# A change to a kernel

A Trainium2 kernel in raw Bass. Each change is traced through the code before it is run; then its result is given, and at the end why.

## The inputs

From the reference program:

~~~python
D_MODEL = 2048
BATCH = 1
SEQ = 256
DEPTH = 1
GRID_W = 64
CTX_LEN = 256
D_FF = 5632
N_MOD = 9
EPS = 1e-6
HG_WIDTH = D_MODEL // 2
HG_HEADS = 8
HG_DK = HG_WIDTH // HG_HEADS
HG_DV = HG_WIDTH // HG_HEADS
CHUNK = 64
HY_WIDTH = D_MODEL - HG_WIDTH
FILT_EMB = 33
FILT_ORDER = 64
DECAY_TARGET = 1e-2
DECAY_FAST_PCT = 0.3
DECAY_SLOW_PCT = 1.5
COL_Q = 3 * HG_WIDTH
COL_G = 4 * HG_WIDTH
COL_HY = 5 * HG_WIDTH
IN_COLS = 5 * HG_WIDTH + 3 * HY_WIDTH
kernel_name = 'hybrid_hgrn2_hyena_macaron_dit'
F32 = jnp.float32
_drawn_inputs = setup_inputs
def setup_inputs(seed: int = 0) -> dict:
    key = jax.random.key(seed)
    ks = iter(jax.random.split(key, 40))
    def nrm(shape, scale):
        return jax.random.normal(next(ks), shape, F32) * scale
    def gain(shape):
        return 1.0 + nrm(shape, 0.02)
    return {
        'x': nrm((BATCH, SEQ, D_MODEL), 1.0),
        'c': nrm((BATCH, D_MODEL), 1.0),
        'ctx': nrm((BATCH, CTX_LEN, D_MODEL), 1.0),
        'c_ctx': nrm((D_MODEL,), 1.0),
        'ada_w': nrm((DEPTH, D_MODEL, N_MOD * D_MODEL), D_MODEL ** -0.5),
        'ada_b': nrm((DEPTH, N_MOD * D_MODEL), 0.02),
        'norm_ffn1': gain((DEPTH, D_MODEL)),
        'ffn1_w1': nrm((DEPTH, D_MODEL, D_FF), D_MODEL ** -0.5),
        'ffn1_w3': nrm((DEPTH, D_MODEL, D_FF), D_MODEL ** -0.5),
        'ffn1_w2': nrm((DEPTH, D_FF, D_MODEL), D_FF ** -0.5),
        'norm_mix': gain((DEPTH, D_MODEL)),
        'w_in': nrm((DEPTH, D_MODEL, IN_COLS), D_MODEL ** -0.5),
        'hg_lb_logits': nrm((2, DEPTH + 1, HG_WIDTH), 0.5),
        'hg_norm': gain((DEPTH, HG_WIDTH)),
        'hy_conv_w': nrm((DEPTH, 3, 3 * HY_WIDTH), 3 ** -0.5),
        'hy_conv_b': nrm((DEPTH, 3 * HY_WIDTH), 0.02),
        'filt_w1': nrm((DEPTH, FILT_EMB, FILT_ORDER), FILT_EMB ** -0.5),
        'filt_b1': nrm((DEPTH, FILT_ORDER), 0.1),
        'filt_w2': nrm((DEPTH, FILT_ORDER, FILT_ORDER), FILT_ORDER ** -0.5),
        'filt_b2': nrm((DEPTH, FILT_ORDER), 0.1),
        'filt_w3': nrm((DEPTH, FILT_ORDER, FILT_ORDER), FILT_ORDER ** -0.5),
        'filt_b3': nrm((DEPTH, FILT_ORDER), 0.1),
        'filt_freq': 1.0 + nrm((DEPTH, FILT_ORDER), 0.1),
        'filt_w_out': nrm((DEPTH, FILT_ORDER, 4 * HY_WIDTH), FILT_ORDER ** -0.5),
        'hy_d': nrm((DEPTH, 2, HY_WIDTH), 0.1),
        'w_out': nrm((DEPTH, D_MODEL, D_MODEL), D_MODEL ** -0.5),
        'norm_ffn2': gain((DEPTH, D_MODEL)),
        'ffn2_w1': nrm((DEPTH, D_MODEL, D_FF), D_MODEL ** -0.5),
        'ffn2_w3': nrm((DEPTH, D_MODEL, D_FF), D_MODEL ** -0.5),
        'ffn2_w2': nrm((DEPTH, D_FF, D_MODEL), D_FF ** -0.5),
        'final_norm': gain((D_MODEL,)),
    }
def setup_inputs(seed=0):
    import zlib
    import numpy as np
    out = dict(_drawn_inputs(seed))
    spreads = {}
    factors = {'ctx': 3.244,
     'norm_ffn1': 5.679,
     'norm_mix': 4.281,
     'hg_norm': 22.471,
     'hy_conv_b': 64.0,
     'filt_b1': 4.866,
     'filt_b2': 3.637,
     'filt_b3': 4.102,
     'filt_freq': 8.0,
     'norm_ffn2': 22.208,
     'final_norm': 7.88}
    for name, (base, spread) in spreads.items():
        noise = np.random.default_rng([zlib.crc32(name.encode()), seed]).standard_normal(out[name].shape)
        drawn = base * np.exp(spread * noise) if base else spread * noise
        out[name] = __import__('jax').numpy.asarray(drawn.astype(out[name].dtype))
    for name, factor in factors.items():
        out[name] = (out[name] * factor).astype(out[name].dtype)
    return out
~~~

## The kernel

This version passes the check below. Parts that the changes do not touch are left out, as marked.

~~~python
from contextlib import ExitStack
import numpy as np
import concourse.bass as bass
from concourse import mybir
F32 = mybir.dt.float32
F32R = mybir.dt.float32r
I32 = mybir.dt.int32
ACT = mybir.ActivationFunctionType
ALU = mybir.AluOpType
P = 128
D = 2048
KB = D // P
SEQ = 256
CTX = 256
TB = SEQ // P
FF = 5632
CHUNK = 256
N_CHUNK = FF // CHUNK
N_MOD = 9
# ... lines 20 to 27 left out
FILT_ORDER = 64
LEVELS = 8
UNIT = 1024
RING = 4
# ... lines 32 to 34 left out
U_CTX = U_FFN1 + 12 * N_CHUNK
U_HG = U_CTX + 12 * PAIRS
U_HY = U_HG + 20 * PAIRS
U_OUT = U_HY + 12 * PAIRS
# ... lines 39 to 48 stand in the diff
    n2 = 2 * SEQ
    t = np.arange(SEQ, dtype=np.float64)
# ... lines 51 to 83 left out
    def __init__(self, base, it=0, per=0):
        self.base, self.it, self.per = base, it, per
    def slot(self, j):
        return j % RING
# ... lines 88 to 92 left out
def build(nc, i, out):
    with ExitStack() as life:
        def sem(name):
            return life.enter_context(nc.semaphore(name))
        def sb(name, shape, dt=F32, scope=life):
            return scope.enter_context(nc.sbuf_tensor(name, shape, dt))
# ... lines 99 to 105 left out
        ones_1 = sb("ones_1", [P, P])
        rows = [sb(f"rows{n}", [P, P]) for n in range(3)]
        cols = [sb(f"cols{n}", [P, P]) for n in range(3)]
        mods = sb("mods", [P, N_MOD, KB, 2])
        silu_c = sb("silu_c", [P, KB, 2])
        scale_a = sb("scale_a", [P, 3, KB, 2])
        gate = sb("gate", [P, 3, KB, 2])
# ... lines 113 to 115 left out
        lbe = sb("lbe", [P, 2, 2, HEADS])
        lbt = sb("lbt", [P, 2, HEADS])
# ... lines 118 to 128 stand in the diff
        first = ExitStack()
        dft = sb("dft", [P, T_COLS], scope=first)
        emb = sb("emb", [FILT_EMB, SEQ], scope=first)
        window = sb("window", [P, TB, HY], scope=first)
# ... lines 133 to 135 left out
        fout = sb("fout", [FILT_ORDER, 2, 512], scope=first)
        hyd_row = sb("hyd_row", [1, 512], scope=first)
        hid = [sb(f"hid{n}", [FILT_ORDER, SEQ], scope=first) for n in range(3)]
# ... lines 139 to 144 left out
        tabs = sb("tabs", [P, TB, 2, 512], scope=first)
        l1inv = sb("l1inv", [P, 512], scope=first)
        tsum = sb("tsum", [P, TB, 512], scope=first)
        tdif = sb("tdif", [P, TB, 512], scope=first)
# ... lines 149 to 223 left out
        bank = [life.enter_context(nc.psum_tensor(f"bank{n}", [P, 512], F32)) for n in range(8)]
        spec_dram = nc.dram_tensor("spec_spill", [2, P, 6, HY], F32, kind="Internal").ap()
        raw_in = [sem(f"raw_in{s}") for s in range(RING)]
        hi_done = sem("hi_done")
# ... lines 228 to 234 stand in the diff
        y_in = sem("y_in")
        tab_in = sem("tab_in")
# ... lines 237 to 248 left out
        fs_in = sem("fs_in")
        fs_taps_pe = sem("fs_taps_pe")
        fs_taps = sem("fs_taps")
        fs_abs = sem("fs_abs")
        fs_l1 = sem("fs_l1")
        fs_inv = sem("fs_inv")
        fs_norm = sem("fs_norm")
        fs_spec = sem("fs_spec")
        fs_out = sem("fs_out")
        fs_dma = sem("fs_dma")
# ... lines 259 to 262 left out
            return {n: sem(f"{tag}_{n}") for n in ("sq", "sum", "mean", "root", "rstd", "xn", "hi", "lo")}
        n1, nctx, nx, n2, nf = [norm_sems(t) for t in ("n1", "nc", "nx", "n2", "nf")]
        mod_done = sem("mod_done")
        def ffn_sems(tag):
            return {n: sem(f"{tag}_{n}") for n in ("silu", "gmul", "ghi", "glo", "bdone", "bfree")}
        fa, fb_ = ffn_sems("ffn1"), ffn_sems("ffn2")
# ... lines 269 to 275 left out
        ms = chain_sems("wout", ("hi", "lo", "res"))
# ... lines 277 to 283 left out
        def col_src(w, kg, c0):
            return w[kg * 4 * P:(kg + 1) * 4 * P, bass.ds(c0, 256)].rearrange("(k p) c -> p k c", p=P)
# ... lines 286 to 298 left out
        def three_pass(o, slot, c0, hi, lo, start, stop):
            nc.tensor.matmul(o, w_hi[slot][:, c0:c0 + P], hi, start=start, stop=False, skip_group_check=True)
            nc.tensor.matmul(o, w_hi[slot][:, c0:c0 + P], lo, start=False, stop=False, skip_group_check=True)
            return nc.tensor.matmul(o, w_lo[slot][:, c0:c0 + P], hi, start=False, stop=stop, skip_group_check=True)
        def col_unit(pe, un, j, kg, outs2, hi, lo, shared):
            pe.wait_ge(lo_done, un.number(j) + 1)
            for k in range(4):
                kb = 4 * kg + k
                for b in range(2):
                    last = three_pass(outs2[b], un.slot(j), k * 256 + b * P, hi(kb), lo(kb),
                                      kb == 0 and (b == 0 or not shared), kb == KB - 1)
            last.then_inc(w_used, 1)
# ... lines 311 to 323 left out
                    nc.vector.tensor_copy(sq_sum[:, 0:ntok], sq[0][:, 0:ntok]).then_inc(s["sum"], 1)
# ... lines 325 to 333 left out
        def modulate_dve(ve, s, which, src, lo, tcs):
# ... lines 335 to 346 left out
            for kb in range(KB):
# ... lines 348 to 355 left out
                ins.then_inc(s["lo"], 1)
        def modulate_act(ac, s, which, hi, tcs):
            shift = (0, 3, 6)[which]
            for kb in range(KB):
                ac.wait_ge(s["xn"], kb + 1)
                for t in range(len(tcs)):
                    ins = nc.scalar.activation(hi(t, kb), xn[kb % 2][:, t * 256:(t + 1) * 256], ACT.Identity,
                                               bias=mods[:, shift, kb, tcs[t]:tcs[t] + 1])
                ins.then_inc(s["hi"], 1)
        n1["hi_ap"] = lambda t, kb: h1_hi[:, t, kb, :]
        nctx["hi_ap"] = lambda t, kb: hc_hi[:, kb, :]
        nx["hi_ap"] = lambda t, kb: hx_hi[:, kb, :]
        n2["hi_ap"] = lambda t, kb: h2_hi[:, kb, :]
        def ffn_loops(eng, base, body, loops):
            start = 0
            for count, ada in loops:
# ... lines 372 to 379 stand in the diff
                load_unit(sy, un, j, col_src(w1 if j < 4 else w3, j % 4, 0))
            def body(un, c, ada, it):
                for j in range(12):
                    if j < 8:
# ... lines 384 to 432 stand in the diff
                    else:
                        last.then_inc(w_used, 1)
            un = Units(base)
            for j in range(8):
                up(un, j, None)
            def body(un, c, ada, it):
                for j in range(12):
                    if j < 8:
# ... lines 441 to 450 stand in the diff
                down(un, j, j, N_CHUNK - 1)
        def ffn_act(ac, s, base, sil, g, g_hi, ntok, loops):
            def silu(un, j, c):
                ac.wait_ge(w_used, used(un, j))
# ... lines 455 to 461 stand in the diff
                    nc.scalar.activation(g_hi[b][:], g[b][:], ACT.Copy).then_inc(s["ghi"], 1)
            un = Units(base)
            for j in range(8):
                round_unit(ac, un, j + AHEAD)
                if j == 3:
                    silu(un, j, 0)
            ghi(0)
# ... lines 469 to 474 stand in the diff
                        ac.wait_ge(w_used, used(un, j))
                        ghi(c + 1)
            ffn_loops(ac, base, body, loops)
            un = Units(base + 8 + 12 * (N_CHUNK - 1))
            for j in range(4):
# ... lines 480 to 498 stand in the diff
                        ve.wait_ge(s["bdone"], c * 12 + (3 * jj + q + 1))
                    else:
# ... lines 501 to 507 stand in the diff
            for j in range(8):
                rest_unit(ve, un, j + AHEAD)
            gmul(un, 7, 0)
            glo(0)
            def body(un, c, ada, it):
                for j in range(12):
                    rest_unit(ve, un, j + AHEAD)
                    if j == 7:
# ... lines 516 to 524 stand in the diff
            for j in range(4):
                if un.number(j + AHEAD) < U_END:
                    rest_unit(ve, un, j + AHEAD)
                add(un, j, j, N_CHUNK - 1)
# ... lines 529 to 547 left out
        def _(sy):
# ... lines 549 to 561 left out
            with sy.Fori(0, 2) as filt:
                for half in range(2):
                    sy.wait_ge(fs_taps_pe, filt * 8 + (half * 4 + 4))
                    for r in range(2):
                        sy.dma_start(fout[:, r, :],
                                     i["filt_w_out"][0][:, bass.ds(filt * (2 * HY) + (r * HY + half * 512), 512)]
                                     ).then_inc(fs_in, 16)
# ... lines 569 to 577 stand in the diff
                for j in range(12):
                    load_unit(sy, un, j, col_src(w_in, j % 4, it * 256 + HG_COLS[j // 4]))
            with sy.Fori(0, PAIRS) as it:
# ... lines 581 to 595 left out
            sy.wait_ge(fin["dma"], 16 * TB)
# ... lines 597 to 599 left out
        def _(po):
# ... lines 601 to 606 stand in the diff
                total = cg[:].rearrange("p d h t -> p d (h t)")
                for lv in range(LEVELS):
                    m = 1 << lv
                    if lv:
                        po.wait_ge(cs["sum"], it * 24 + 3 * lv)
                    pair = total.rearrange("p d (n s) -> p d n s", s=2)
                    behind, before = halves(csum[:, 0], m)[:, :, 0, :], halves(csum[:, 1], m)[:, :, 1, :]
                    shape = list(behind.shape)
                    nc.gpsimd.tensor_tensor(behind, behind, pair[:, 0, :, 1:2].to_broadcast(shape), ALU.add
                                            ).then_inc(cs["sum"], 1)
# ... lines 617 to 619 left out
                    nc.gpsimd.tensor_tensor(nxt, pair[:, :, :, 0], pair[:, :, :, 1], ALU.add).then_inc(cs["sum"], 1)
                    total = nxt
# ... lines 622 to 626 left out
            with po.Fori(0, PAIRS) as it:
                po.wait_ge(xs["init"], it + 1)
                po.wait_ge(xs["log"], it * 2 + 2)
                for lv in range(LEVELS):
# ... lines 631 to 635 left out
                    behind, before = halves(xe[:, 0], m), halves(xe[:, 1], m)
# ... lines 637 to 645 left out
            po.wait_ge(xs["mix"], 1 + PAIRS)
            po.dma_start(dfty[:], i["t_dft"]).then_inc(ys["tab"], 16)
            with po.Fori(0, PAIRS) as it:
                po.wait_ge(ys["specfree"], it + 1)
                for f in range(2):
                    po.dma_start(spec[:, f, :, :, :].rearrange("p a b c -> p (a b) c"),
                                 spec_dram[f][:, :, bass.ds(it * 256, 256)]).then_inc(ys["spec"], 16)
        SMALL = 16 * (len(ROWS) + 9)
        @block.tensor
# ... lines 655 to 660 stand in the diff
            for n in range(3):
# ... lines 662 to 664 left out
            for n in range(3):
                if n:
                    pe.wait_ge(fm_sin, n)
                nc.tensor.matmul(bank[0][0:FILT_ORDER, 0:SEQ], fw1[:] if n == 0 else fw23[:, n - 1, :],
                                 emb[:] if n == 0 else hid[n - 1][:], start=True, stop=True).then_inc(fm_pe, 1)
# ... lines 670 to 685 left out
            pe.wait_ge(tab_in, 32)
# ... lines 687 to 713 stand in the diff
                            ins = nc.tensor.matmul(bank[5 if (half * 5 + o) % 2 else 7][:],
# ... lines 715 to 723 stand in the diff
            ffn_pe(pe, fa, U_FFN1, lambda k: h1_hi[:, :, k, :], lambda k: h1_lo[:, :, k, :], g1_hi, g1_lo, 512, F1_LOOPS)
            norm_pe(pe, nctx, 256)
            pe.wait_ge(nctx["lo"], KB)
            with pe.Fori(0, PAIRS) as it:
# ... lines 728 to 791 left out
            with pe.Fori(0, PAIRS) as it:
# ... lines 793 to 797 left out
                for f in range(2):
# ... lines 799 to 816 left out
                    for b in range(2):
                        for n, (ri, fb) in enumerate(((0, 0), (0, 1), (1, 0), (1, 1))):
                            tab = (T_ITR, T_ITI)[ri] + fb * 256
# ... lines 820 to 842 left out
        @block.scalar
# ... lines 844 to 849 stand in the diff
            ac.wait_ge(lb_dve, 3)
            nc.scalar.activation(lbe[:], lbe[:], ACT.Exp).then_inc(lb_act, 1)
            for n in range(3):
                ac.wait_ge(fm_dve, 6 * (n + 1))
                nc.scalar.activation(hid[n][:], ang[n % 2][:], ACT.Sin).then_inc(fm_sin, 1)
            for g in range(16):
                ac.wait_ge(tr_done, g + 1)
                dst = x_res if g < 8 else y_res
                nc.scalar.activation(dst[:, 2 * (g % 8):2 * (g % 8) + 2, :].rearrange("p a c -> p (a c)"),
                                     bank[g % 4][:], ACT.Copy).then_inc(tr_out, 1)
            ac.wait_ge(tr_out, 16)
# ... lines 861 to 868 stand in the diff
                                             ).then_inc(fs_out, 1)
                    ac.wait_ge(fs_out, filt * 10 + (half * 5 + 7))
# ... lines 871 to 882 stand in the diff
                ac.wait_ge(w_used, value)
                nc.scalar.activation(k_ap, bank[b][:], ACT.Sigmoid, scale=-1.0)
                nc.scalar.activation(g_ap, bank[b][:], ACT.Sigmoid).then_inc(s["gate"], 1)
                ac.wait_ge(s["gate"], it * 2 + (d + 1))
                ac.wait_ge(s["cur"], it + 1)
                for h in range(2):
                    ins = nc.scalar.activation(g_ap[:, h * 256:(h + 1) * 256], g_ap[:, h * 256:(h + 1) * 256], ACT.Ln,
                                               scale=cur[:, 4 + 2 * d + h:5 + 2 * d + h], bias=cur[:, 2 * d + h:2 * d + h + 1])
                ins.then_inc(s["log"], 1)
                for h in range(2):
                    ins = nc.scalar.activation(k_ap[:, h * 256:(h + 1) * 256], k_ap[:, h * 256:(h + 1) * 256], ACT.Copy,
                                               scale=cur[:, 4 + 2 * d + h:5 + 2 * d + h])
# ... lines 895 to 956 left out
            with ac.Fori(0, PAIRS) as it:
                un = Units(U_HY, it, 12)
                for j in range(12):
                    round_unit(ac, un, j + AHEAD)
                    if j % 4 == 3:
# ... lines 962 to 964 left out
                        for b in range(2):
                            c0 = p * 8 + b * 4
                            ins = nc.scalar.activation(conv[:, p, b, :], bank[p][:, b * 256:(b + 1) * 256], ACT.Identity,
                                                       scale=y_cur[:, c0 + 1:c0 + 2], bias=y_cur[:, c0 + 3:c0 + 4])
                        ins.then_inc(ys["cb"], 1)
                for f in range(2):
                    ac.wait_ge(ys["tpe"], it * 2 + (f + 1))
                    nc.scalar.activation(flat(ut[:]), bank[3][:], ACT.Copy).then_inc(ys["ut"], 1)
            ac.wait_ge(ys["z"], 2 + 2 * PAIRS)
            for n in range(4):
                nc.scalar.activation(m_hi[:, 4 * n:4 * n + 4, :], mix[:, 4 * n:4 * n + 4, :], ACT.Copy).then_inc(ms["hi"], 1)
# ... lines 976 to 979 left out
            ac.wait_ge(ms["res"], 2 + KB // 2)
# ... lines 981 to 987 stand in the diff
                ac.wait_ge(fin["tr"], g + 1)
                nc.scalar.activation(xt[:, a, q * 512:(q + 1) * 512], bank[g % 4][:], ACT.Copy).then_inc(fin["ev"], 1)
# ... lines 990 to 995 stand in the diff
            ve.sem_inc(xs["pred"], 2)
            ve.sem_inc(ys["z"], 2)
            ve.sem_inc(ys["specfree"], 1)
            ve.sem_inc(ms["res"], 2)
            for n in range(3):
                ve.wait_ge(rows_t, n + 1)
                nc.vector.tensor_copy(cols[n][:, 0:N_COLS[n]], bank[n][:, 0:N_COLS[n]]).then_inc(cols_done, 1)
# ... lines 1003 to 1020 left out
            for part in range(3):
                for w in range(4):
                    c0 = w * 24 + part * 8
                    dst = hy_cols[:, :, part * 8:(part + 1) * 8].rearrange("p a (b w) -> p a b w", w=4)[:, :, :, w]
# ... lines 1025 to 1049 left out
                nc.vector.tensor_scalar(r[:], a[:], PI, -PI, ALU.min, ALU.max).then_inc(fm_dve, 1)
            norm_dve(ve, n1, 512)
# ... lines 1052 to 1069 stand in the diff
                    ve.wait_ge(fs_spec, filt * 10 + (half * 5 + 5))
                    nc.vector.tensor_tensor(tsum[:], taps[:, :, 0, :], taps[:, :, 1, :], ALU.add)
                    nc.vector.tensor_tensor(tdif[:], taps[:, :, 1, :], taps[:, :, 0, :], ALU.subtract).then_inc(fs_inv, 1)
                    ve.wait_ge(fs_inv, filt * 8 + (half * 4 + 2))
                    for a in range(TB):
                        nc.vector.tensor_tensor(tsum[:, a, :], tsum[:, a, :], l1inv[:], ALU.mult)
                        ins = nc.vector.tensor_tensor(tdif[:, a, :], tdif[:, a, :], l1inv[:], ALU.mult)
                        ins.then_inc(fs_inv, 1)
# ... lines 1078 to 1115 stand in the diff
            with ve.Fori(0, PAIRS) as it:
                un = Units(U_CTX, it, 12)
                ve.wait_ge(cs["stout"], it + 1)
                nc.vector.tensor_copy(c_cur[:], hg_cols[:, bass.ds(it, 1), :].rearrange("p a c -> p (a c)")).then_inc(cs["cur"], 1)
# ... lines 1120 to 1261 left out
~~~

## The check

Each version is built for the chip and then run in the instruction-level simulator with its race detector on. The run must end, and the outputs must be finite and agree with the reference within bounds. A version can fail by a data race, a semaphore race, a deadlock, NaN or inf, wrong values, a read of memory that it has not written, or a refusal by the build. The simulator fills memory that was never written with NaN and refuses most reads of bytes that still belong to an earlier tile. The race detector takes semaphore waits and drains, with what follows from them, as order. Queue order serves between TensorE's matmuls and transposes, except in the row-tile case below; on another engine it does not order a compute instruction's write after an earlier compute instruction's read, whatever the distance. It also counts as data races, when nothing orders them, two engines on one PSUM bank and 32-partition quadrant, reads included; two matmuls from different row tiles of one tiling mode into one bank and quadrant; and two Pool instructions in which different Q7 cores both read or both write the same 16 partitions, the cores being counted from each operand's start partition. A wait on an engine's compute instruction covers its earlier compute instructions. Most reads of SBUF or PSUM bytes last written under another tensor's name are refused, padding included.

## Change 1, to the kernel above

~~~diff
--- before.py
+++ after.py
@@ -39,10 +39,14 @@
 U_FFN2 = U_OUT + 4 * (KB // 2)
 U_END = U_FFN2 + 12 * N_CHUNK
 ADA_FIRST = 3
-ADA_LOOPS = 16
-ADA_PER = (N_MOD - ADA_FIRST) * (KB // 2) // ADA_LOOPS
+HALF = 1024
+ADA_FIRST_H = 2 * ADA_FIRST
+ADA_BOTH = 4
+ADA_LATENT = 8
 FILT_STEPS = 4
-ADA_STEP = ADA_FIRST * (KB // 2) // FILT_STEPS
+ADA_BODY = 3 * KB
+ADA_PE = (3, 6, 9, 12, 15)
+ADA_EW = KB - len(ADA_PE)
 T_COS, T_SIN, T_COSN, T_SINN, T_ITR, T_ITI = 0, 512, 1024, 1280, 1792, 2304
 T_COLS = 2816
 def shape_tables():
@@ -118,11 +122,15 @@
         hg_cols = sb("hg_cols", [P, PAIRS, 10])
         hy_cols = sb("hy_cols", [P, PAIRS, 24])
         states = sb("states", [P, PAIRS, 4, DK])
-        sq = [sb(f"sq{s}", [P, 512]) for s in range(2)]
+        ada_sum = [states[:, 2 * t:2 * t + 2].rearrange("p a n c -> p (a n c)") for t in range(2)]
+        sq2 = sb("sq2", [P, 2 * 512])
+        sq = [sq2[:, n * 512:(n + 1) * 512] for n in range(2)]
         sq_sum = sb("sq_sum", [P, 512])
         root = sb("root", [P, 512])
         rstd = sb("rstd", [P, 512])
-        xn = [sb(f"xn{s}", [P, 512]) for s in range(2)]
+        xn2 = sb("xn2", [P, 2 * 512])
+        xn = [xn2[:, n * 512:(n + 1) * 512] for n in range(2)]
+        ada_prod = [sq2, xn2]
         ffn1 = ExitStack()
         y_res = sb("y_res", [P, KB, CTX], scope=ffn1)
         ada_raw = [sb(f"ada_raw{s}", [P, UNIT], scope=ffn1) for s in range(RING)]
@@ -228,7 +236,11 @@
         lo_done = sem("lo_done")
         w_used = sem("w_used")
         ada_in = [sem(f"ada_in{s}") for s in range(RING)]
+        ada_x = sem("ada_x")
+        ada_c = sem("ada_c")
+        ada_add = sem("ada_add")
         ada_used = sem("ada_used")
+        ada_pe = sem("ada_pe")
         ada_out = sem("ada_out")
         small_in = sem("small_in")
         x_in = sem("x_in")
@@ -372,8 +384,8 @@
                 with eng.Fori(0, count) as it:
                     body(Units(base + 8 + 12 * start, it, 12), it + start if start else it, ada, it)
                 start += count
-        F1_LOOPS = ((ADA_LOOPS, True), (N_CHUNK - 1 - ADA_LOOPS, False))
-        F2_LOOPS = ((N_CHUNK - 1, False),)
+        F1_LOOPS = ((ADA_BOTH, 2), (ADA_LATENT, 1), (N_CHUNK - 1 - ADA_BOTH - ADA_LATENT, 0))
+        F2_LOOPS = ((N_CHUNK - 1, 0),)
         def ffn_sync(sy, base, w1, w3, w2, loops):
             un = Units(base)
             for j in range(8):
@@ -384,49 +396,100 @@
                         load_unit(sy, un, j, col_src(w1 if j < 4 else w3, j % 4, (c + 1) * CHUNK))
                     else:
                         load_unit(sy, un, j, row_src(w2, c, j - 8))
-                    if ada:
-                        load_ada(sy, ADA0 + j, it, 12, lambda pair: (it * ADA_PER + (pair + ADA_FIRST * KB // 2)) * 256, j)
+                    for m in ada_at(j) if ada else ():
+                        sy.wait_ge(ada_x, c * KB + (RING + ADA_FIRST_H * ADA_EW + m - 3))
+                        if ada == 2:
+                            sy.wait_ge(ada_c, c * KB + (RING + ADA_FIRST_H * ADA_EW + m - 3))
+                        load_ada(sy, m, c + ADA_FIRST_H)
+                if ada == 2:
+                    sy.wait_ge(ada_c, c * KB + (RING + ADA_FIRST_H * ADA_EW + KB))
+            if len(loops) > 1:
+                sy.wait_ge(ada_pe, 1 + ADA_FIRST_H)
             ffn_loops(sy, base, body, loops)
             un = Units(base + 8 + 12 * (N_CHUNK - 1))
             for j in range(4):
                 load_unit(sy, un, j, row_src(w2, N_CHUNK - 1, j))
-        ADA0 = ADA_FIRST * KB // 2 * 4
         ada_w = i["ada_w"][0]
-        def load_ada(sy, n0, it, per, col, j):
-            sy.wait_ge(ada_used, it * per + (n0 + 1))
-            sy.dma_start(ada_raw[j % RING][:].rearrange("p (a c) -> p a c", a=4),
-                         col_src(ada_w, j % 4, col(j // 4))).then_inc(ada_in[j % RING], 16)
-        def ada_unit(pe, n0, it, per, j, to):
-            pe.wait_ge(ada_in[j % RING], (it * (per // RING) + (n0 // RING + 1)) * 16)
-            for k in range(4):
-                kb = 4 * (j % 4) + k
-                for b in range(2):
-                    last = nc.tensor.matmul(bank[to][:, 2 * b:2 * b + 2],
-                                            ada_raw[j % RING][:, k * 256 + b * P:k * 256 + (b + 1) * P],
-                                            silu_c[:, kb, :], start=(kb == 0 and b == 0), stop=(kb == KB - 1),
-                                            skip_group_check=True)
-            last.then_inc(ada_used, 1)
-        mods_flat = mods[:].rearrange("p m k t -> p (m k t)")
-        def ada_take(ve, used_value, pair, to):
-            ve.wait_ge(ada_used, used_value)
-            nc.vector.tensor_copy(mods_flat[:, bass.ds(pair * 4, 4)], bank[to][:, 0:4]).then_inc(ada_out, 1)
+        def ada_at(j):
+            return range(2 * j, 2 * j + 2) if j < 8 else ()
+        def load_ada(sy, m, half):
+            sy.dma_start(ada_raw[m % RING][:], ada_w[m % KB * P:(m % KB + 1) * P, bass.ds(half * HALF, HALF)]
+                         ).then_inc(ada_in[m % RING], 16)
+        def ada_landed(eng, m, first, it, per):
+            eng.wait_ge(ada_in[m % RING], (it * (per // RING) + ((first + m) // RING + 1)) * 16)
+        def ew_before(m):
+            return sum(n % KB not in ADA_PE for n in range(m))
+        def pe_before(m):
+            return m - ew_before(m)
+        def first_slot_free(sy, m, it):
+            last = m - RING
+            wrap = ADA_BODY if last < 0 else 0
+            if (last + wrap) % KB in ADA_PE:
+                value = pe_before(last + wrap + 1) - (pe_before(ADA_BODY) if wrap else 0)
+                sy.wait_ge(ada_used, it * pe_before(ADA_BODY) + (RING + value))
+            else:
+                value = ew_before(last + wrap + 1) - (ew_before(ADA_BODY) if wrap else 0)
+                sy.wait_ge(ada_x, it * ew_before(ADA_BODY) + (RING + value))
+                sy.wait_ge(ada_c, it * ew_before(ADA_BODY) + (RING + value))
+        def first_units(ms):
+            return [m for m in ms if m % KB not in ADA_PE]
+        def ada_vector(ve, m, x_done, half):
+            kb = m % KB
+            if kb == 0:
+                ve.wait_ge(ada_pe, half + 1)
+                nc.vector.tensor_scalar(ada_sum[0], ada_raw[m % RING][:], silu_c[:, kb, 0:1], None, ALU.mult
+                                        ).then_inc(ada_x, 1)
+            else:
+                ve.wait_ge(ada_x, x_done)
+                nc.vector.scalar_tensor_tensor(out=ada_sum[0], in0=ada_raw[m % RING][:], scalar=silu_c[:, kb, 0:1],
+                                               in1=ada_sum[0], op0=ALU.mult, op1=ALU.add).then_inc(ada_x, 1)
+        def ada_scalar(ac, m, n, added, half):
+            kb = m % KB
+            if kb == 0:
+                ac.wait_ge(ada_pe, half + 1)
+                dst = ada_sum[1]
+            else:
+                ac.wait_ge(ada_add, added)
+                dst = ada_prod[n % 2][:]
+            nc.scalar.activation(dst, ada_raw[m % RING][:], ACT.Copy, scale=silu_c[:, kb, 1:2]).then_inc(ada_c, 1)
+        def ada_gpsimd(po, n, c_done, added):
+            po.wait_ge(ada_c, c_done)
+            po.wait_ge(ada_add, added)
+            nc.gpsimd.tensor_tensor(ada_sum[1], ada_sum[1], ada_prod[n % 2][:], ALU.add).then_inc(ada_add, 1)
+        def ada_total(pe, to, streams, fresh):
+            for b in range(HALF // P):
+                for t in range(streams):
+                    ins = nc.tensor.matmul(bank[to][:, 2 * b + t:2 * b + t + 1], ada_sum[t][:, b * P:(b + 1) * P],
+                                           ones_1[:, 0:1], start=fresh and b == 0 and t == 0, stop=True,
+                                           skip_group_check=True)
+            ins.then_inc(ada_pe, 1)
+        mods_flat = mods[:].rearrange("p m k t -> p (m k) t")
+        def ada_take(ve, half, to, streams):
+            ve.wait_ge(ada_pe, half + 2)
+            nc.vector.tensor_copy(mods_flat[:, bass.ds(half * 8, 8), 0:streams],
+                                  bank[to][:, 0:16].rearrange("p (b t) -> p b t", t=2)[:, :, 0:streams]).then_inc(ada_out, 1)
+        DOWN = {512: (4, 5, 6), 256: (4, 5, 6, 7)}
+        def up_bank(b, ntok):
+            return bank[b][:, 0:ntok] if ntok == 512 else bank[b // 2][:, b % 2 * 256:(b % 2 + 1) * 256]
         def ffn_pe(pe, s, base, hi, lo, g_hi, g_lo, ntok, loops):
+            downs = DOWN[ntok]
             def out(b):
-                return bank[b][:, 0:ntok]
+                return up_bank(b, ntok)
             def up(un, j, c):
                 if c is not None and j in (0, 4):
                     pe.wait_ge(s["silu"] if j == 0 else s["gmul"], c * 2 + 2)
                 b0 = 0 if j < 4 else 2
-                col_unit(pe, un, j, j % 4, [out(b0), out(b0 + 1)], hi, lo, False)
+                col_unit(pe, un, j, j % 4, [out(b0), out(b0 + 1)], hi, lo, ntok == 256)
             def down(un, j, jj, c):
                 if jj == 0:
                     pe.wait_ge(s["glo"], c * 2 + 2)
                 pe.wait_ge(lo_done, un.number(j) + 1)
                 for q in range(4):
                     d = 4 * jj + q
-                    pe.wait_ge(s["bfree"], c * KB + (d + 1))
+                    before = d - len(downs) if d >= len(downs) else 15 - (15 - d) % len(downs) - KB
+                    pe.wait_ge(s["bfree"], c * KB + (before + 1 + KB))
                     for f in range(2):
-                        last = three_pass(bank[4 + d % 2][:, 0:ntok], un.slot(j), f * 512 + q * P,
+                        last = three_pass(bank[downs[d % len(downs)]][:, 0:ntok], un.slot(j), f * 512 + q * P,
                                           g_hi[f][:], g_lo[f][:], f == 0, f == 1)
                     if q < 3:
                         last.then_inc(s["bdone"], 1)
@@ -441,10 +504,12 @@
                         up(un, j, c)
                     else:
                         down(un, j, j - 8, c)
-                    if ada:
-                        if j % 4 == 0:
-                            pe.wait_ge(ada_out, it * ADA_PER + (ADA_FIRST * KB // 2 + j // 4 + 1 - (j > 0)))
-                        ada_unit(pe, ADA0 + j, it, 12, j, 6 + j // 4 % 2)
+                    if ada and j == 10:
+                        pe.wait_ge(ada_x, c * KB + (RING + ADA_FIRST_H * ADA_EW + KB))
+                        if ada == 2:
+                            pe.wait_ge(ada_add, c * (KB - 1) + (1 + ADA_FIRST_H * (ADA_EW - 1) + KB - 1))
+                        pe.wait_ge(ada_out, c + (ADA_FIRST_H + 1))
+                        ada_total(pe, 7, ada, True)
             ffn_loops(pe, base, body, loops)
             un = Units(base + 8 + 12 * (N_CHUNK - 1))
             for j in range(4):
@@ -455,7 +520,7 @@
                 for b in range(2):
                     if not (isinstance(c, int) and c == 0):
                         ac.wait_ge(s["gmul"], c * 2 + (b + 1 - 2))
-                    nc.scalar.activation(sil[b][:], bank[b][:, 0:ntok], ACT.Silu).then_inc(s["silu"], 1)
+                    nc.scalar.activation(sil[b][:], up_bank(b, ntok), ACT.Silu).then_inc(s["silu"], 1)
             def ghi(c):
                 for b in range(2):
                     ac.wait_ge(s["gmul"], c * 2 + (b + 1))
@@ -469,6 +534,10 @@
             def body(un, c, ada, it):
                 for j in range(12):
                     round_unit(ac, un, j + AHEAD)
+                    for m in ada_at(j) if ada == 2 else ():
+                        ada_landed(ac, m, ADA_FIRST_H * KB, c, KB)
+                        added = 0 if m <= 1 else m - 2
+                        ada_scalar(ac, m, m - 1, c * (KB - 1) + (1 + ADA_FIRST_H * (ADA_EW - 1) + added), c + ADA_FIRST_H)
                     if j == 3:
                         silu(un, j, c + 1)
                     if j == 11:
@@ -480,19 +549,20 @@
                 if un.number(j + AHEAD) < U_END:
                     round_unit(ac, un, j + AHEAD)
         def ffn_dve(ve, s, base, sil, g, g_hi, g_lo, ntok, res, gt, loops):
-            ve.sem_inc(s["bfree"], 2)
+            ve.sem_inc(s["bfree"], KB)
+            downs = DOWN[ntok]
             def gmul(un, j, c):
                 ve.wait_ge(w_used, used(un, j))
                 for b in range(2):
                     ve.wait_ge(s["silu"], c * 2 + (b + 1))
-                    nc.vector.tensor_tensor(g[b][:], sil[b][:], bank[2 + b][:, 0:ntok], ALU.mult).then_inc(s["gmul"], 1)
+                    nc.vector.tensor_tensor(g[b][:], sil[b][:], up_bank(2 + b, ntok), ALU.mult).then_inc(s["gmul"], 1)
             def glo(c):
                 for b in range(2):
                     ve.wait_ge(s["ghi"], c * 2 + (b + 1))
                     nc.vector.tensor_tensor(g_lo[b][:], g[b][:], g_hi[b][:].bitcast(F32), ALU.subtract).then_inc(s["glo"], 1)
             def add(un, j, jj, c):
                 if jj == 0:
-                    ve.wait_ge(s["bfree"], c * KB + 2)
+                    ve.wait_ge(s["bfree"], c * KB + KB)
                 for q in range(4):
                     d = 4 * jj + q
                     if q < 3:
@@ -501,7 +571,7 @@
                         ve.wait_ge(w_used, used(un, j))
                     for t, part in enumerate(res):
                         ins = nc.vector.scalar_tensor_tensor(
-                            out=part[:, d, :], in0=bank[4 + d % 2][:, t * 256:(t + 1) * 256],
+                            out=part[:, d, :], in0=bank[downs[d % len(downs)]][:, t * 256:(t + 1) * 256],
                             scalar=gate[:, gt, d, t:t + 1], in1=part[:, d, :], op0=ALU.mult, op1=ALU.add)
                     ins.then_inc(s["bfree"], 1)
             un = Units(base)
@@ -516,9 +586,11 @@
                         gmul(un, j, c + 1)
                     if j >= 8:
                         add(un, j, j - 8, c)
-                    if ada and j % 4 == 3:
-                        ada_take(ve, it * 12 + (ADA0 + j + 1 + RING),
-                                 it * ADA_PER + (ADA_FIRST * KB // 2 + j // 4), 6 + j // 4 % 2)
+                    for m in ada_at(j) if ada else ():
+                        ada_landed(ve, m, ADA_FIRST_H * KB, c, KB)
+                        ada_vector(ve, m, c * KB + (RING + ADA_FIRST_H * ADA_EW + m), c + ADA_FIRST_H)
+                if ada:
+                    ada_take(ve, c + ADA_FIRST_H, 7, ada)
                 glo(c + 1)
             ffn_loops(ve, base, body, loops)
             un = Units(base + 8 + 12 * (N_CHUNK - 1))
@@ -569,9 +641,9 @@
                     sy.wait_ge(fs_norm, filt * 2 + (half + 1))
                     sy.dma_start(hyd_row[:], i["hy_d"][0][bass.ds(filt, 1), half * 512:(half + 1) * 512]
                                  ).then_inc(fs_hyd, 16)
-                    for j in range(4 * ADA_STEP):
-                        load_ada(sy, half * 4 * ADA_STEP + j, filt, 8 * ADA_STEP,
-                                 lambda pair: (filt * (2 * ADA_STEP) + (half * ADA_STEP + pair)) * 256, j)
+                    for m in range(24 * half, 24 * half + 24):
+                        first_slot_free(sy, m, filt)
+                        load_ada(sy, m, filt * 3 + m // KB)
             ffn_sync(sy, U_FFN1, i["ffn1_w1"][0], i["ffn1_w3"][0], i["ffn1_w2"][0], F1_LOOPS)
             with sy.Fori(0, PAIRS) as it:
                 un = Units(U_CTX, it, 12)
@@ -601,6 +673,17 @@
             nc.gpsimd.memset(ones_d[:], 1.0 / D).then_inc(memsets, 1)
             nc.gpsimd.memset(ones_h[:], 1.0 / DK).then_inc(memsets, 1)
             nc.gpsimd.memset(ones_1[:], 1.0).then_inc(memsets, 1)
+            po.sem_inc(ada_add, 1)
+            with po.Fori(0, 2) as filt:
+                for m in first_units(range(ADA_BODY)):
+                    if m % KB:
+                        n = ew_before(m) - (m // KB + 1)
+                        ada_gpsimd(po, n, filt * (3 * ADA_EW) + (RING + ew_before(m) + 1),
+                                   filt * (3 * (ADA_EW - 1)) + (1 + n))
+            with po.Fori(0, ADA_BOTH) as it:
+                for m in range(1, KB):
+                    ada_gpsimd(po, m - 1, it * KB + (RING + ADA_FIRST_H * ADA_EW + m + 1),
+                               it * (KB - 1) + (1 + ADA_FIRST_H * (ADA_EW - 1) + m - 1))
             with po.Fori(0, PAIRS) as it:
                 po.wait_ge(cs["log"], it * 2 + 2)
                 po.wait_ge(cs["init"], it + 1)
@@ -655,6 +738,7 @@
         def _(pe):
             pe.sem_inc(w_used, RING)
             pe.sem_inc(ada_used, RING)
+            pe.sem_inc(ada_pe, 1)
             pe.sem_inc(fs_taps_pe, 4)
             pe.sem_inc(fs_spec, 5)
             pe.wait_ge(small_in, SMALL)
@@ -687,27 +771,21 @@
             pe.wait_ge(n1["root"], 1)
             with pe.Fori(0, 2) as filt:
                 for half in range(2):
-                    def ada_pairs(first, count):
-                        for pair in range(first, first + count):
-                            pe.wait_ge(ada_out, filt * (2 * ADA_STEP) + (half * ADA_STEP + pair + 1))
-                            for j in range(4 * pair, 4 * pair + 4):
-                                ada_unit(pe, half * 4 * ADA_STEP + j, filt, 8 * ADA_STEP, j, 6)
-                    ada_pairs(0, 1)
-                    pe.wait_ge(fs_in, filt * 64 + (half * 32 + 32))
-                    pe.wait_ge(fs_taps, filt * 8 + (half * 4 + 4))
-                    for a in range(TB):
-                        for r in range(2):
-                            nc.tensor.matmul(bank[2 * a + r][:], hid[2][:, a * P:(a + 1) * P], fout[:, r, :],
-                                             start=True, stop=True).then_inc(fs_taps_pe, 1)
-                    ada_pairs(1, 2)
-                    pe.wait_ge(fs_abs, filt * 2 + (half + 1))
-                    for n in range(4):
-                        ins = nc.tensor.matmul(bank[4][:], ones_1[:], tabs[:, n // 2, n % 2, :], start=(n == 0), stop=(n == 3))
-                    ins.then_inc(fs_l1, 1)
-                    ada_pairs(3, 1)
-                    pe.wait_ge(fs_norm, filt * 2 + (half + 2))
-                    for o, (tab, part) in enumerate(((T_COS, tsum), (T_COS + P, tsum), (T_SIN, tdif), (T_SIN + P, tdif),
-                                                     (T_COSN, tsum))):
+                    def units(*ms):
+                        for m in ms:
+                            if m % KB == ADA_PE[0]:
+                                pe.wait_ge(ada_out, filt * 3 + (m // KB + 1))
+                            ada_landed(pe, m, 0, filt, ADA_BODY)
+                            for b in range(HALF // P):
+                                ins = nc.tensor.matmul(bank[6][:, 2 * b:2 * b + 2], ada_raw[m % RING][:, b * P:(b + 1) * P],
+                                                       silu_c[:, m % KB, :], start=(m % KB == ADA_PE[0] and b == 0),
+                                                       stop=False, skip_group_check=True)
+                            ins.then_inc(ada_used, 1)
+                    def total(h):
+                        pe.wait_ge(ada_x, filt * (3 * ADA_EW) + (RING + (h + 1) * ADA_EW))
+                        pe.wait_ge(ada_add, filt * (3 * (ADA_EW - 1)) + (1 + (h + 1) * (ADA_EW - 1)))
+                        ada_total(pe, 6, 2, False)
+                    def spectra(o, tab, part):
                         pe.wait_ge(fs_out, filt * 10 + (half * 5 + o + 1))
                         for a in range(TB):
                             step = 256 if tab != T_COSN else P
@@ -715,9 +793,33 @@
                                                    dft[:, tab + a * step:tab + a * step + P], part[:, a, :],
                                                    start=(a == 0), stop=(a == 1))
                         ins.then_inc(fs_spec, 1)
-                        if o == 2:
-                            ada_pairs(4, 1)
-                    ada_pairs(5, 1)
+                    if half:
+                        units(25)
+                    pe.wait_ge(fs_in, filt * 64 + (half * 32 + 32))
+                    pe.wait_ge(fs_taps, filt * 8 + (half * 4 + 4))
+                    for a in range(TB):
+                        for r in range(2):
+                            nc.tensor.matmul(bank[2 * a + r][:], hid[2][:, a * P:(a + 1) * P], fout[:, r, :],
+                                             start=True, stop=True).then_inc(fs_taps_pe, 1)
+                    units(*((28, 31) if half else (3,)))
+                    if half:
+                        total(1)
+                    pe.wait_ge(fs_abs, filt * 2 + (half + 1))
+                    for n in range(4):
+                        ins = nc.tensor.matmul(bank[4][:], ones_1[:], tabs[:, n // 2, n % 2, :], start=(n == 0), stop=(n == 3))
+                    ins.then_inc(fs_l1, 1)
+                    units(*((35, 38) if half else (6, 9)))
+                    pe.wait_ge(fs_norm, filt * 2 + (half + 2))
+                    spectra(0, T_COS, tsum)
+                    spectra(1, T_COS + P, tsum)
+                    spectra(2, T_SIN, tdif)
+                    units(41 if half else 12)
+                    spectra(3, T_SIN + P, tdif)
+                    spectra(4, T_COSN, tsum)
+                    units(*((44, 47) if half else (15,)))
+                    total(2 if half else 0)
+                    if not half:
+                        units(19, 22)
             pe.wait_ge(fs_taps, 20)
             pe.wait_ge(fs_out, 22)
             pe.wait_ge(n1["lo"], KB)
@@ -844,6 +946,7 @@
         def _(ac):
             ac.sem_inc(cs["stout"], 1)
             ac.sem_inc(fs_out, 2)
+            ac.sem_inc(ada_c, RING)
             ac.wait_ge(cols_done, 3)
             nc.scalar.activation(silu_c[:, :, 0], cols[2][:, 96:112], ACT.Silu)
             nc.scalar.activation(silu_c[:, :, 1], cols[2][:, 112:128], ACT.Silu).then_inc(silu_done, 1)
@@ -861,8 +964,17 @@
             norm_act(ac, n1, [x_res, y_res], 512)
             with ac.Fori(0, 2) as filt:
                 for half in range(2):
+                    def products(first, end):
+                        for m in first_units(range(first, end)):
+                            ada_landed(ac, m, 0, filt, ADA_BODY)
+                            n = ew_before(m) - (m // KB + 1)
+                            ada_scalar(ac, m, n, filt * (3 * (ADA_EW - 1)) + (1 + max(n - 1, 0)), filt * 3 + m // KB)
+                    products(24 * half, 24 * half + 4)
                     ac.wait_ge(fs_tz, filt * 2 + (half + 1))
                     nc.scalar.activation(tabs[:], taps[:], ACT.Abs).then_inc(fs_abs, 1)
+                    products(24 * half + 4, 24 * half + 13)
+                    if half:
+                        ac.wait_ge(fs_dma, filt * 64 + 32)
                     for o in range(5):
                         ac.wait_ge(fs_spec, filt * 10 + (half * 5 + o + 6))
                         nc.scalar.activation(spec_out[:, o, :], bank[5 if (half * 5 + o) % 2 else 7][:], ACT.Copy
@@ -871,12 +983,13 @@
                     dst = spec_dram[bass.ds(filt, 1)].rearrange("a p s c -> (a p) s c")[:, :, half * 512:(half + 1) * 512]
                     ac.dma_start(dst[:, 0:5, :], spec_out[:]).then_inc(fs_dma, 16)
                     ac.dma_start(dst[:, 5:6, :], spec_out[:, 1:2, :]).then_inc(fs_dma, 16)
-                    ac.wait_ge(fs_dma, filt * 64 + (half * 32 + 32))
+                    products(24 * half + 13, 24 * half + 24)
+                ac.wait_ge(fs_dma, filt * 64 + 64)
             for j in range(AHEAD):
                 round_unit(ac, Units(0), j)
             modulate_act(ac, n1, 0, n1["hi_ap"], (0, 1))
             ffn_act(ac, fa, U_FFN1, s1, g1, g1_hi, 512, F1_LOOPS)
-            ac.wait_ge(fa["bfree"], 2 + KB * N_CHUNK)
+            ac.wait_ge(fa["bfree"], KB + KB * N_CHUNK)
             norm_act(ac, nctx, [y_res], 256)
             modulate_act(ac, nctx, 1, nctx["hi_ap"], (1,))
             def gates(s, it, d, b, k_ap, g_ap, cur, value):
@@ -981,7 +1094,7 @@
             norm_act(ac, n2, [x_res], 256)
             modulate_act(ac, n2, 2, n2["hi_ap"], (0,))
             ffn_act(ac, fb_, U_FFN2, s2, g2, g2_hi, 256, F2_LOOPS)
-            ac.wait_ge(fb_["bfree"], 2 + KB * N_CHUNK)
+            ac.wait_ge(fb_["bfree"], KB + KB * N_CHUNK)
             norm_act(ac, nf, [x_res], 256)
             for g in range(8):
                 a, q = g // 4, g % 4
@@ -990,6 +1103,7 @@
         @block.vector
         def _(ve):
             ve.sem_inc(ada_out, 1)
+            ve.sem_inc(ada_x, RING)
             ve.sem_inc(fs_taps, 4)
             ve.sem_inc(fs_norm, 1)
             ve.sem_inc(xs["mix"], 1)
@@ -1052,18 +1166,20 @@
             ve.wait_ge(tab_in, 32)
             with ve.Fori(0, 2) as filt:
                 for half in range(2):
-                    def take(pair):
-                        value = filt * (8 * ADA_STEP) + (half * 4 * ADA_STEP + 4 * pair + 4 + RING)
-                        ada_take(ve, value, filt * (2 * ADA_STEP) + (half * ADA_STEP + pair), 6)
-                    take(0)
+                    def sums(first, end):
+                        for m in first_units(range(24 * half + first, 24 * half + end)):
+                            ada_landed(ve, m, 0, filt, ADA_BODY)
+                            ada_vector(ve, m, filt * (3 * ADA_EW) + (RING + ew_before(m)), filt * 3 + m // KB)
+                    sums(0, 4)
                     for n in range(4):
                         ve.wait_ge(fs_taps_pe, filt * 8 + (half * 4 + n + 5))
                         nc.vector.tensor_tensor(taps[:, n // 2, n % 2, :], bank[n][:],
                                                 window[:, n // 2, half * 512:(half + 1) * 512], ALU.mult).then_inc(fs_taps, 1)
                     ve.wait_ge(fs_taps, filt * 8 + (half * 4 + 8))
                     nc.vector.memset(taps[0:1, 0, 1, :], 0.0).then_inc(fs_tz, 1)
-                    take(1)
-                    take(2)
+                    sums(4, 8)
+                    if half:
+                        ada_take(ve, filt * 3 + 1, 6, 2)
                     ve.wait_ge(fs_l1, filt * 2 + (half + 1))
                     nc.vector.reciprocal(l1inv[:], bank[4][:]).then_inc(fs_inv, 1)
                     ve.wait_ge(fs_tz, filt * 2 + (half + 1))
@@ -1078,38 +1194,40 @@
                     ve.wait_ge(fs_inv, filt * 8 + (half * 4 + 4))
                     ve.wait_ge(fs_hyd, filt * 32 + (half * 16 + 16))
                     nc.vector.tensor_tensor(tsum[0:1, 0, :], tsum[0:1, 0, :], hyd_row[:], ALU.add).then_inc(fs_norm, 1)
-                    take(3)
-                    take(4)
-                    take(5)
-            def finish_mods(m0, m1):
+                    sums(8, 16)
+                    if not half:
+                        ada_take(ve, filt * 3, 6, 2)
+                    sums(16, 24)
+                    if half:
+                        ada_take(ve, filt * 3 + 2, 6, 2)
+            def finish_mods(m0, m1, both):
                 for t in range(2):
-                    for m in range(m0, m1):
+                    for m in range(m0, m1 if t == 0 else both):
                         bias = cols[0][:, m * KB:(m + 1) * KB] if m < 8 else cols[1][:, 0:KB]
                         ins = nc.vector.tensor_tensor(mods[:, m, :, t], mods[:, m, :, t], bias, ALU.add)
                 ins.then_inc(mod_done, 1)
-            def norm_scale(which, m):
+            def norm_scale(which, m, streams):
                 g = C_GAIN[which]
-                for t in range(2):
-                    ins = nc.vector.scalar_tensor_tensor(out=scale_a[:, which, :, t], in0=mods[:, m, :, t], scalar=1.0,
-                                                         in1=cols[1][:, g:g + KB], op0=ALU.add, op1=ALU.mult)
-                return ins
-            ve.wait_ge(ada_out, 1 + ADA_FIRST * KB // 2)
-            finish_mods(0, ADA_FIRST)
+                for t in range(streams):
+                    nc.vector.scalar_tensor_tensor(out=scale_a[:, which, :, t], in0=mods[:, m, :, t], scalar=1.0,
+                                                   in1=cols[1][:, g:g + KB], op0=ALU.add, op1=ALU.mult)
+            ve.wait_ge(ada_out, 1 + ADA_FIRST_H)
+            finish_mods(0, ADA_FIRST, ADA_FIRST)
             ve.wait_ge(mod_done, 1)
-            norm_scale(0, 1)
+            norm_scale(0, 1, 2)
             nc.vector.tensor_scalar(gate[:, 0], mods[:, 2], 0.5, None, ALU.mult).then_inc(mod_done, 1)
             for j in range(AHEAD):
                 rest_unit(ve, Units(0), j)
             ve.wait_ge(mod_done, 2)
             modulate_dve(ve, n1, 0, [x_res, y_res], lambda t, kb: h1_lo[:, t, kb, :], (0, 1))
             ffn_dve(ve, fa, U_FFN1, s1, g1, g1_hi, g1_lo, 512, [x_res, y_res], 0, F1_LOOPS)
-            ve.wait_ge(ada_out, 1 + N_MOD * KB // 2)
-            finish_mods(ADA_FIRST, N_MOD)
+            ve.wait_ge(ada_out, 1 + 2 * N_MOD)
+            finish_mods(ADA_FIRST, N_MOD, 5)
             ve.wait_ge(mod_done, 3)
-            norm_scale(1, 4)
-            norm_scale(2, 7)
+            norm_scale(1, 4, 2)
+            norm_scale(2, 7, 1)
             nc.vector.tensor_copy(gate_x[:], mods[:, 5, :, 0])
-            nc.vector.tensor_scalar(gate[:, 2], mods[:, 8], 0.5, None, ALU.mult).then_inc(mod_done, 1)
+            nc.vector.tensor_scalar(gate[:, 2, :, 0], mods[:, 8, :, 0], 0.5, None, ALU.mult).then_inc(mod_done, 1)
             norm_dve(ve, nctx, 256)
             ve.wait_ge(mod_done, 4)
             modulate_dve(ve, nctx, 1, [y_res], lambda t, kb: hc_lo[:, kb, :], (1,))
~~~

### Trace

1. The diff, in order.
- Constants: `ADA_BODY`=48 units per filter trip. `ADA_PE`=(3,6,9,12,15) stay on TensorE, so `ADA_EW`=11.
- Buffers: `ada_sum` views `states`; `sq2` and `xn2` replace the `sq`/`xn` pairs and serve as `ada_prod`.
- Semaphores: new `ada_x` (Vector), `ada_c` (Scalar), `ada_add` (Pool), `ada_pe` (TensorE).
- FFN: loops (4,2), (8,1), (9,0); `load_ada` moves [128,1024] rows; `ada_total` and `ada_take` use bank 7; down banks become 4,5,6 or 4..7; up halves are packed for 256 tokens; `bfree` starts at 16.
- Filter loop: sync loads 24 units per half with `first_slot_free`; Pool gets its add loops; TensorE gets `units`, `total`, `spectra`; Scalar gets `products`; Vector gets `sums`.
- `finish_mods` and `norm_scale` are narrowed to the streams used.

2. Shapes. `ada_sum[t]` is `states[:, 2t:2t+2]`, 2·4·128 = 1024 columns with four pairs, which equals `HALF`. `ada_take` writes eight (m k) columns from half·8. Column 2b+t of the bank is output column 128b+p of that half. Halves 0..5 give mods 0..2, halves 6..9 give mods 3 and 4 in both streams, and 10..17 give mods 5..8 for stream 0. Later readers use `mods[:,5,:,0]`, `mods[:,8,:,0]` and `norm_scale(2, 7, 1)`, so no unwritten stream-1 column is read.

3. Bank 6 accumulation. The start is set only for unit 3 of a half at b=0. By the Trainium skill's PSUM page, it clears the whole bank's bits; the other columns' first writes find clear bits and overwrite. `ada_total` with fresh False then adds. In the FFN, fresh is True at b=0, t=0 only. Sound.

4. Down banks. With three banks, d=0 gives before = 15−0−16 = −1, value 16c+16, whose previous user is d=15. d=1 gives 15−2−16 = −3, value 16c+14, d=13, same bank. d=3 waits 16c+17, which is d=0. With four banks, d=0 maps to d=12 of the previous trip. Correct for every slot. Packed up halves set start at b=0 only (`shared`), and the `silu` and `gmul` waits require both reads of a bank.

5. Product buffers. Product n waits `ada_add` ≥ 1+30·filt+max(n−1,0), so the add of n−2 has finished reading the buffer. The direct write to `ada_sum[1]` waits `ada_pe` ≥ half+1, and TensorE's total waited for the adds and `ada_x`. No race.

6. Does each load wait on the right unit? Load m waits for unit m−4. If that is an EW unit it needs both `ada_x` and `ada_c` at RING + ew_before(m−3). For m=0 at filt=0, last = 44+wrap is a TensorE unit: 14−15 = −1, value 3, met by the initial 4. The counts agree.

7. Can the filter loop's order block? Half 0, filt 0:
- TensorE runs taps, units(3), L1, units(6,9), spectra 0..2, units(12), spectra 3,4, units(15), total(0), units(19,22).
- Scalar runs products of 0,1,2, then abs, then products from range(4,13), then the spectra copies, then range(13,24).
- Load 12 needs unit 8. Vector does 8 after the norm, and Scalar does 8 before the copies. Unit 12 arrives, so spectra 3 and 4 follow.
- Load 15 needs 11, which Scalar also does before the copies.
- Products 13 and 14 come after the copies; total(0) comes after all five spectra.
- Loads 19..23 need 15..19, all reachable. Half 0 completes.

8. Half 1, filt 0, up to the spectra. TensorE takes unit 25 (load needs 21, done). Vector and Scalar take 24, 26, 27, and taps follow. Units 28 and 31 need 24 and 27. Total(1) needs 29 and 30, which Vector does after the taps and Scalar after abs. L1 is issued, then unit 35. Unit 38 needs 34, which Vector takes in `sums(8, 16)` after the norm. The norm needs only `fs_l1` and `hyd_row`, both already issued. Scalar takes 32,33,34,36. Load 36 needs 32, which Vector does after the norm. So far everything moves, and spectra 0, 1, 2 are issued.

9. Next on TensorE is `units(41 if half else 12)`. 41%16 = 9, a TensorE unit. `ada_landed` waits `ada_in[1]` ≥ (41//4+1)·16 = 176, the eleventh load of that slot, which is load 41 itself.
- Load 41 has last = 37, and 37%16 = 5 is an EW unit. TensorE units below 38 are 3,6,9,12,15,19,22,25,28,31,35, eleven of them, so ew_before(38)=27 and sync waits `ada_c` ≥ 31.
- Scalar before its copies runs `products(24 * half + 4, 24 * half + 13)` = range(28,37), which stops at 36. Its count is then 4+26 = 30.
- Product 37 belongs to `products(24 * half + 13, 24 * half + 24)`, after the loop over five spectra copies.

10. Can Scalar leave that loop? It waits `fs_spec` ≥ filt*10+half*5+o+6. For o=3 that is 14. TensorE seeded 5, added 5 in half 0 and 3 in half 1 (spectra 0,1,2): 13. Spectra 3 is behind units(41) in TensorE's program. The extra wait `fs_dma` ≥ 32 is met by half 0's two DMAs. So:
- Scalar waits for spectra 3.
- TensorE waits for load 41.
- Sync waits for `ada_c` 31.
- Scalar supplies that only after the copies.
The cycle is closed. Does another engine raise `ada_c` or `fs_spec`? Printed increments are only Scalar's and TensorE's. Nothing opens it.

11. Remaining: in the FFN, sync's load of m waits on Vector at trip step j−2, which first runs `rest_unit` of j−2+AHEAD. The value of `AHEAD` is left out, so that stays undecided. Nothing printed ahead of half 1 gives a race or an unwritten read.

12. The forecast rests on steps 9 and 10. The cycle involves no timing and arises in the first filter trip, half 1, on every schedule, before any output exists. A stop with engines waiting on each other is expected.

Verdict before the run: it deadlocks (chance of passing: 3 in 100).

### Result

The version deadlocked.

~~~text
DeadlockException: Deadlock detected!
simulate(): machine quiescent with 38 timeline(s) still parked — deadlock:
  Core 0: ACT waits for PE, PE waits for SP, SP waits for ACT.
  The program has branches, so an instruction said to be still to come may never run.
  Core 0: ACT is stuck at I-7108 (Activation, kernel.py:980): fs_spec (Sem140) is 13 and must be >= 14. PE
~~~

## Trying a fix

Steps 9 and 10 found this: ACT's `fs_spec` at 13 of 14 is the wait before copy o=3 in half 1. The message is cut after that wait. Product 37 must precede the copies; half 0's printed boundary has no such slip.

~~~diff
--- before.py
+++ after.py
@@ -973,5 +973,5 @@
                     ac.wait_ge(fs_tz, filt * 2 + (half + 1))
                     nc.scalar.activation(tabs[:], taps[:], ACT.Abs).then_inc(fs_abs, 1)
-                    products(24 * half + 4, 24 * half + 13)
+                    products(24 * half + 4, 24 * half + 14)
                     if half:
                         ac.wait_ge(fs_dma, filt * 64 + 32)
@@ -984,5 +984,5 @@
                     ac.dma_start(dst[:, 0:5, :], spec_out[:]).then_inc(fs_dma, 16)
                     ac.dma_start(dst[:, 5:6, :], spec_out[:, 1:2, :]).then_inc(fs_dma, 16)
-                    products(24 * half + 13, 24 * half + 24)
+                    products(24 * half + 14, 24 * half + 24)
                 ac.wait_ge(fs_dma, filt * 64 + 64)
             for j in range(AHEAD):
~~~

Product 37 needs load 37, which needs unit 33 on Vector and Scalar and waits for no spectra. Then `ada_c` reaches 31, load 41 starts and spectra 3 follows. Half 0 moves product 13 forward; its load needs only unit 9, which TensorE does before the spectra. Units and counts are unchanged. The main risk is a second fault in the FFN, which has not yet run: a left-out `AHEAD` above 2 could block sync there. Chance of passing: 66 in 100.

The patched version passed the check.

The run confirms that the cycle is gone and that the FFN loops run through. The version was not run on a chip. The patch cures the fault: product 37 now precedes the copies. It gives up the later place of product 13 in half 0, which needed no move.

Three phrases of the forecast are too strong. Product 37 need not precede all the copies: it must precede the wait before copy o=3. Load 13 does not need "only unit 9", since sync issues load 12 first. Load 37 follows `fs_spec` ≥ 10 through Vector, so "no spectra" holds for half 1's alone.

## Why change 1 failed

The deciding rule comes from the code: an engine runs its program in order, so an increment placed behind a wait cannot help to satisfy that wait.

Before the change, `load_ada` waited for `ada_used` alone. TensorE raised it in its own order. In the filter loop, the change made Scalar, beside Vector, a consumer of each elementwise unit's slot.

Scalar's increment lies behind its own unmet wait, so a chip would hang as well (not run).

The trace in hindsight. Step 6 has a wrong expression that changes nothing: it writes last = 44+wrap, where the code gives last = −4 and last + wrap = 44. Its value of 3 holds. Step 8 says that the norm needs only `fs_l1` and `hyd_row`; Vector also waits there for `fs_spec` ≥ 10, which half 0's five spectra meet, so this changes nothing either. The forecast was right, and steps 9 and 10 decided it.

Step 11 left the FFN order open because `AHEAD` is not printed. The deadlock comes before that loop, so the first result does not settle it. The patched version passes with the FFN's load waits and Vector's order there unchanged, which settles it for that version.

To carry over. When ring-slot loads are gated by the slots' consumers, take each load's slot predecessor and check that every consumer issues it before any wait that depends on the user of the new load, or of a later load, since one engine issues the loads in order. Do this for each unrolled half separately, because here half 0 ran through and half 1 did not.
